# A change to a kernel

A Trainium2 kernel in Tile for eight cores. Each change is traced through the code before it is run; then its result is given, and at the end why.

## The inputs

From the reference program:

~~~python
D_MODEL = 1024
BATCH = 1
SEQ = 256
DEPTH = 1
HEAD_DIM = D_MODEL // 16
N_FOX_HEADS = 8
N_MOBA_HEADS = 8
FOX_WIDTH = N_FOX_HEADS * HEAD_DIM
MOBA_WIDTH = N_MOBA_HEADS * HEAD_DIM
IN_COLS = 3 * FOX_WIDTH + N_FOX_HEADS + 3 * MOBA_WIDTH + 2 * D_MODEL
Q_BLOCK = 128
MOBA_BLOCK = 256
MOBA_TOPK = 3
MOBA_Q_CHUNK = 32
PEER_HEADS = 8
PEER_N_KEYS = 128
PEER_N_EXPERTS = PEER_N_KEYS * PEER_N_KEYS
PEER_TOPK = 16
PEER_QUERY_DIM = 256
PEER_HALF = PEER_QUERY_DIM // 2
PEER_TOKEN_CHUNK = 128
EPS = 1e-6
NEG = -1e30
kernel_name = "hybrid_fox_moba_peer_adaln_block"
_drawn_inputs = setup_float32
def setup_float32(seed: int = 0) -> dict:
    key = jax.random.key(0)
    ks = jax.random.split(key, 20)
    D = D_MODEL
    nrm = lambda k, shape, s: jax.random.normal(k, shape, jnp.float32) * s
    return {
        "x": nrm(ks[0], (BATCH, SEQ, D), 1.0),
        "c": nrm(ks[1], (BATCH, D), 1.0),
        "w_ada": nrm(ks[2], (DEPTH, D, 6 * D), D ** -0.5),
        "b_ada": nrm(ks[3], (DEPTH, 6 * D), 0.02),
        "norm1_g": 1.0 + nrm(ks[4], (DEPTH, D), 0.05),
        "w_in": nrm(ks[5], (DEPTH, D, IN_COLS), D ** -0.5),
        "b_fgate": jnp.linspace(1.0, 4.0, N_FOX_HEADS, dtype=jnp.float32)[None, :] + nrm(ks[6], (DEPTH, N_FOX_HEADS), 0.1),
        "fox_q_g": 1.0 + nrm(ks[7], (DEPTH, HEAD_DIM), 0.05),
        "fox_k_g": 1.0 + nrm(ks[8], (DEPTH, HEAD_DIM), 0.05),
        "moba_q_g": 1.0 + nrm(ks[9], (DEPTH, HEAD_DIM), 0.05),
        "moba_k_g": 1.0 + nrm(ks[10], (DEPTH, HEAD_DIM), 0.05),
        "w_up_fox": nrm(ks[11], (DEPTH, FOX_WIDTH, D), FOX_WIDTH ** -0.5),
        "w_up_moba": nrm(ks[12], (DEPTH, MOBA_WIDTH, D), MOBA_WIDTH ** -0.5),
        "w_out": nrm(ks[13], (DEPTH, D, D), D ** -0.5),
        "norm2_g": 1.0 + nrm(ks[14], (DEPTH, D), 0.05),
        "w_peer_q": nrm(ks[15], (DEPTH, D, PEER_HEADS * PEER_QUERY_DIM), D ** -0.5),
        "peer_sub_keys": nrm(ks[16], (DEPTH, PEER_HEADS, 2, PEER_N_KEYS, PEER_HALF), PEER_HALF ** -0.5),
        "peer_u": nrm(ks[17], (DEPTH, PEER_N_EXPERTS, D), D ** -0.5),
        "peer_v": nrm(ks[18], (DEPTH, PEER_N_EXPERTS, D), (PEER_HEADS * PEER_TOPK) ** -0.5),
    }
def setup_float32(seed=0):
    import zlib
    import numpy as np
    out = dict(_drawn_inputs(seed))
    spreads = {}
    factors = {'b_ada': 3.555,
     'norm1_g': 3.81,
     'fox_q_g': 8.0,
     'fox_k_g': 8.0,
     'moba_q_g': 8.0,
     'moba_k_g': 8.0,
     'norm2_g': 7.963}
    for name, (base, spread) in spreads.items():
        noise = np.random.default_rng([zlib.crc32(name.encode()), seed]).standard_normal(out[name].shape)
        drawn = base * np.exp(spread * noise) if base else spread * noise
        out[name] = jnp.asarray(drawn.astype(out[name].dtype))
    for name, factor in factors.items():
        out[name] = (out[name] * factor).astype(out[name].dtype)
    return out
def setup_inputs():
    return {k: jnp.asarray(v).astype(jnp.bfloat16) for k, v in setup_float32(0).items()}
~~~

## The kernel

This version passes the check below. Parts that the changes do not touch are left out, as marked.

~~~python
import concourse.bass as bass
from concourse import mybir
F32 = mybir.dt.float32
BF = mybir.dt.bfloat16
U32 = mybir.dt.uint32
AL = mybir.AluOpType
ACT = mybir.ActivationFunctionType
AX = mybir.AxisListType
GROUPS = [list(range(8))]
ALL = ("core_a", "core_b", "hbm")
def input_shard_spec():
    return {
        "c": (None, ALL),
        "w_ada": (None, ALL, None),
        "w_up_fox": (None, None, ALL),
        "w_up_moba": (None, None, ALL),
        "w_out": (None, ALL, None),
        "b_fgate": (None, ALL),
        "w_peer_q": (None, None, ALL),
        "peer_sub_keys": (None, ALL, None, None, None),
        "peer_u": (None, ALL, None),
        "peer_v": (None, ALL, None),
    }
def kernel(tc, ins, outs):
    nc = tc.nc
    P = nc.gpsimd
    def dep(later, earlier, sync=True):
        cls = mybir.DependencyClass.Sync if sync else mybir.DependencyClass.NoSync
        tc.add_manual_dep(later.ins, earlier.ins.name, mybir.DependencyInfo(cls, mybir.DependencyReason.DATA),
                          reason="order")
    class InOrder:
        def __init__(self, engine):
            self.engine, self.last = engine, None
        def __getattr__(self, name):
            f = getattr(self.engine, name)
            if name in ("partition_id", "dma_start"):
                return f
            def call(*a, **k):
                i = f(*a, **k)
                if self.last is not None:
                    dep(i, self.last, sync=False)
                self.last = i
                return i
            return call
    V, S, T = InOrder(nc.vector), InOrder(nc.scalar), InOrder(nc.tensor)
    mm = T.matmul
    def exchange(dst, src, pat, kind, **how):
        with tc.collective(replica_groups=GROUPS, shared_outs=[dst], sems=1) as cc:
            (r,) = cc.sems
            inc = cc.remote_dma_broadcast_einops(dst, src, remote_sem=r, **{kind: pat}, **how)
            cc.wait_inc(r, inc, acquire=[dst])
    def gather(dst, src):
        exchange(dst, src, "R p f -> S p R f", "repeat")
    def alltoall(dst, src):
        exchange(dst, src, "R p S f -> S p R f", "rearrange")
    with tc.sbuf_pool(name="sb", bufs=1) as sb, tc.psum_pool(name="ps", bufs=6) as psp, \
            tc.psum_pool(name="pr", bufs=2) as psr:
        shared = {"wa2": "s2", "wt": "s2", "wa1": "s3", "gs0": "s3", "xr": "s4", "gs1": "s4",
                  "junk": "s5", "h2": "s5", "hh": "s6", "oa0": "s6", "hl": "s7", "oa1": "s7", "wg": "s8", "ob0": "s8",
                  "wi": "s9", "ob1": "s9", "ya": "s10", "y0_s": "s10", "xo_s": "s11", "y0_r": "s11"}
        def tile(name, shape, dt=F32):
            return sb.tile(shape, dt, name=name, tag=shared.get(name, name))
        def bank(name, dt=F32, pool=psp):
            n = 512 if dt == F32 else 1024
            return pool.tile([128, n], dt, name=name, tag="bank")
        last_act = [S.preload_act_table_set("natural_log_exp_and_others")]
        def act(*a, **k):
            i = S.activation(*a, **k)
            dep(i, last_act[0], sync=False)
            return i
        def switch(name, prev):
            i = S.preload_act_table_set(name)
            dep(i, prev, sync=False)
            last_act[0] = i
            return i
        win = ins["w_in"][0]
        last_load = []
        def load(out, in_, after=None):
            i = nc.sync.dma_start(out=out, in_=in_)
            if last_load:
                dep(i, last_load[-1], sync=False)
            last_load.append(i)
            if after is not None:
                dep(i, after)
            return i
        cc_ = tile("cc", [128, 1], BF)
        S.dma_start(out=cc_[:], in_=ins["c"][0].rearrange("(p o) -> p o", o=1))
        vec = tile("vec", [64, 128], BF)
        S.dma_start(out=vec[0:8, :], in_=ins["norm1_g"][0].rearrange("(k p) -> k p", p=128))
        S.dma_start(out=vec[8:16, :], in_=ins["norm2_g"][0].rearrange("(k p) -> k p", p=128))
        S.dma_start(out=vec[16:64, :], in_=ins["b_ada"][0].rearrange("(k p) -> k p", p=128))
        brow = tile("brow", [128, 1], BF)
        V.memset(brow[:], 0.0)
        xr = tile("xr", [128, 2, 1024], BF)
        load(xr[:, 0], ins["x"][0, 0:128])
# ... lines 96 to 98 left out
        pidv = V.partition_id()
        wi = tile("wi", [128, 8, 385], BF)
        def load_wi(j, o, after=None):
            return load(wi[:, :, j * 64:(j + 1) * 64],
                        win[:, bass.ds(pid * 64 + o, 64)].rearrange("(k p) c -> p k c", p=128), after)
        for j, o in enumerate((0, 1544)):
# ... lines 105 to 107 left out
        V.memset(ones_w[:], 1.0)
        def warm(n):
            pw_ = bank("warm", pool=psr)
            for i in range(n):
                mm(pw_[:, 0:256], ones_w[:, 0:128], ones_w[:], start=True, stop=True)
        warm(18)
        ones_b = tile("ones_b", [128, 128], BF)
        ident = tile("ident", [128, 128], BF)
        V.memset(ones_b[:], 1.0)
        P.affine_select(out=ident[:], in_=ones_b[:], pattern=[[1, 128]], base=0, channel_multiplier=-1,
                        compare_op=AL.is_equal, fill=0.0)
        slopes = tile("slopes", [128, 8])
# ... lines 120 to 122 left out
        kpos = tile("kpos", [1, 256])
        P.iota(kpos[:], pattern=[[1, 256]], base=0, channel_multiplier=0, allow_small_or_imprecise_dtypes=True)
        P.memset(alib[:], 0.0)
        eps = tile("eps", [128, 1])
# ... lines 127 to 131 left out
        V.tensor_scalar(alib[0:1, :], kpos[:], slopes[0:1, bass.ds(pidv, 1)], None, AL.mult)
        ones_f = tile("ones_f", [128, 128])
        P.memset(ones_f[:], 1.0)
        identf = tile("identf", [128, 128])
        P.affine_select(out=identf[:], in_=ones_f[:], pattern=[[1, 128]], base=0, channel_multiplier=-1,
                        compare_op=AL.is_equal, fill=0.0)
        tri = tile("tri", [128, 256])
        P.memset(tri[:, 128:256], 1.0)
        P.affine_select(out=tri[:, 0:128], in_=ones_f[:], pattern=[[1, 128]], base=0, channel_multiplier=-1,
                        compare_op=AL.is_ge, fill=0.0)
        ec = tile("ec", [128, 1])
        act(ec[:], cc_[:], ACT.Exp, scale=-1.0)
        V.tensor_scalar_add(ec[:], ec[:], 1.0)
        V.reciprocal(ec[:], ec[:])
        V.tensor_tensor(ec[:], ec[:], cc_[:], AL.mult)
        sc = tile("sc", [128, 2], BF)
        V.tensor_copy(sc[:, 0:1], ec[:])
        V.tensor_tensor(sc[:, 1:2], ec[:], sc[:, 0:1], AL.subtract)
        def modulation(name, w, n, between=None):
            pm = bank(f"pm{name}")
            for j in range(n):
                if between and j == 24:
                    between()
                mm(pm[:, 2 * j:2 * j + 2], w[:, j * 128:(j + 1) * 128], sc[:], start=(j == 0), stop=(j == n - 1))
            mp = tile(f"mp{name}", [128, n])
            i_ = V.tensor_reduce(mp[:], pm[:, 0:2 * n].rearrange("p (j two) -> p j two", two=2), AX.X, AL.add)
            mg = tile(f"mg{name}", [128, 8, n])
            gather(mg[:], mp[:])
            return mg, i_
        def total(name, mg, n):
            m = tile(f"m{name}", [128, n])
            V.tensor_reduce(m[:], mg[:].rearrange("p r j -> p j r"), AX.X, AL.add)
            return m
        junk = tile("junk", [128, 1024], BF)
        rst = tile("rst", [128, 2])
        xn = {}
        dgh = [tile(f"dgh{b}", [128, 128], BF) for b in range(2)]
        dgl = [tile(f"dgl{b}", [128, 128], BF) for b in range(2)]
        def rms(b):
            o = slice(b, b + 1)
            act(junk[:], xr[:, b], ACT.Square, accum_out=rst[:, o])
            act(rst[:, o], rst[:, o], ACT.Ln, scale=1.0 / 1024, bias=eps[:])
            return act(rst[:, o], rst[:, o], ACT.Exp, scale=-0.5)
        def diagonal_high(b):
            V.tensor_scalar(dgh[b][:], ident[:], rst[:, b:b + 1], None, AL.mult)
        def diagonal_low(b):
            V.scalar_tensor_tensor(dgl[b][:], ident[:], rst[:, b:b + 1], dgh[b][:], AL.mult, AL.subtract)
        def diagonal_pool(b):
            dg = tile("dg", [128, 128])
            P.tensor_scalar(dg[:], ident[:], rst[:, b:b + 1], None, AL.mult)
            P.tensor_copy(dgh[b][:], dg[:])
            P.tensor_tensor(dgl[b][:], dg[:], dgh[b][:], AL.subtract)
        def scaled(b, ks, name):
            px = bank(name)
            for i, k in enumerate(ks):
                for n_, dg in ((0, dgh[b]), (1, dgl[b])):
                    mm(px[:, i * 128:(i + 1) * 128], xr[:, b, k * 128:(k + 1) * 128], dg[:], start=(n_ == 0), stop=(n_ == 1))
                xn[b, k] = px[:, i * 128:(i + 1) * 128]
        rms0 = rms(0)
        small_loads = [S.dma_start(out=brow[0:1, :], in_=ins["b_fgate"][:, :])]
        for row, lo, nm in ((0, 0, "fox_q_g"), (0, 64, "moba_q_g"), (1, 0, "fox_k_g"), (1, 64, "moba_k_g")):
            small_loads.append(S.dma_start(out=gvec[row:row + 1, lo:lo + 64], in_=ins[nm][:, :]))
        for i_ in small_loads:
            dep(i_, rms0, sync=False)
        diagonal_high(0)
        ms1, mod_mm = modulation("1", wa1, 16)
        diagonal_low(0)
        scaled(0, (0, 1), "px00")
        scaled(0, (4, 5), "px01")
        negm = tile("negm", [128, 128], BF)
        zer = tile("zer", [128, 128])
        P.memset(zer[:], 0.0)
        P.affine_select(out=negm[:], in_=zer[:], pattern=[[-1, 128]], base=0, channel_multiplier=1,
                        compare_op=AL.is_ge, fill=-1e30)
        iota = tile("iota", [128, 128, 8], BF)
        iok = tile("iok", [128, 16, 16], BF)
        P.iota(iota[:], pattern=[[1, 128], [0, 8]], base=0, channel_multiplier=0, allow_small_or_imprecise_dtypes=True)
        P.iota(iok[:], pattern=[[0, 16], [1, 16]], base=0, channel_multiplier=0, allow_small_or_imprecise_dtypes=True)
        pvt = bank("pvt", BF)
        T.transpose(pvt[:, 0:64], vec[0:64, :], ident[0:64, 0:64])
        vt = tile("vt", [128, 64])
        V.tensor_copy(vt[:], pvt[:, 0:64])
        bvt = vt[:, 16:64]
        scaled(0, (2, 3), "px02")
        scaled(0, (6, 7), "px03")
        warm(6)
        gg = tile("gg", [128, 1])
        def gains():
            pgt = bank("pgt", BF, pool=psr)
            T.transpose(pgt[:, 0:2], gvec[:], ident[0:2, 0:2])
            V.tensor_copy(gt[:], pgt[:, 0:2])
            V.tensor_tensor(gg[:], gt[:, 0:1], gt[:, 1:2], AL.mult)
        gt = tile("gt", [128, 2])
        load_wi(2, 512, after=mod_mm)
        load_wi(3, 2056)
        load(wi[:, :, 384:385], win[:, bass.ds(pid + 1536, 1)].rearrange("(k p) c -> p k c", p=128))
        for j, o in ((4, 1024), (5, 2568)):
            load_wi(j, o)
        load(xr[:, 1], ins["x"][0, 128:256])
        m1 = total("1", ms1, 16)
        a1 = tile("a1", [128, 8])
        sh1 = tile("sh1", [128, 8])
        bhl = tile("bhl", [128, 8, 2], BF)
        V.tensor_tensor(a1[:], m1[:, 8:16], bvt[:, 8:16], AL.add)
        V.scalar_tensor_tensor(a1[:], a1[:], 1.0, vt[:, 0:8], AL.add, AL.mult)
        hh = tile("hh", [128, 2, 8, 128], BF)
        hl = tile("hl", [128, 2, 8, 128], BF)
        def split(b, ks=(0, 4, 2, 6, 1, 5, 3, 7)):
            for k in ks:
                act(hh[:, b, k, :], xn[b, k], ACT.Copy, scale=a1[:, k:k + 1])
                V.scalar_tensor_tensor(hl[:, b, k, :], xn[b, k], a1[:, k:k + 1], hh[:, b, k, :], AL.mult, AL.subtract)
        P.tensor_tensor(sh1[:], m1[:, 0:8], bvt[:, 0:8], AL.add)
        P.tensor_copy(bhl[:, :, 0], sh1[:])
        P.tensor_tensor(bhl[:, :, 1], sh1[:], bhl[:, :, 0], AL.subtract)
        split(0)
        uT = tile("uT", [128, 8, 2048], BF)
        wg = tile("wg", [128, 8, 2, 128], BF)
        for j in range(2):
            load(wg[:, :, j, :], win[:, bass.ds(pid * 128 + 3080 + j * 1024, 128)].rearrange("(k p) c -> p k c", p=128))
        wup = tile("wup", [128, 8, 128], BF)
        load(wup[0:64], ins["w_up_fox"][0].rearrange("(h p) c -> p h c", p=64))
        load(wup[64:128], ins["w_up_moba"][0].rearrange("(h p) c -> p h c", p=64))
        wo = tile("wo", [128, 1024], BF)
        xw = tile("xw", [32, 1024], BF)
        wa2 = tile("wa2", [128, 4096], BF)
        kr = tile("kr", [128, 2, 128], BF)
        wq = tile("wq", [128, 8, 256], BF)
        vv = tile("vv", [128, 16, 1024], BF)
        def load_v(i, after=None, src="peer_v"):
            return load(vv[:, 2 * i:2 * i + 2, :],
                        ins[src][0, i * 256:(i + 1) * 256, :].rearrange("(a p) d -> p a d", p=128), after)
        load(wa2[:], ins["w_ada"][0, :, 2048:6144])
        bcol = tile("bcol", [128, 3])
        fsum = tile("fsum", [128, 1])
        fpr = tile("fpr", [128, 8])
        def qk_bias():
            pbias = bank("pbias", pool=psr)
            for j in range(2):
                for k in range(8):
                    mm(pbias[:, 2 * j:2 * j + 2], wi[:, k, j * 128:(j + 1) * 128], bhl[:, k, :],
                       start=(j == 0 and k == 0), stop=(j == 1 and k == 7))
            V.tensor_reduce(bcol[:, 0:2], pbias[:, 0:4].rearrange("p (j two) -> p j two", two=2), AX.X, AL.add)
        def value_bias():
            pvb = bank("pvb")
            for k in range(8):
                mm(pvb[:, 0:2], wi[:, k, 256:384], bhl[:, k, :], start=(k == 0), stop=(k == 7))
            return lambda: V.tensor_reduce(bcol[:, 2:3], pvb[:, 0:2], AX.X, AL.add)
        def forget_bias():
            V.tensor_tensor(fpr[:], sh1[:], wi[:, :, 384], AL.mult)
            V.tensor_reduce(fsum[:], fpr[:], AX.X, AL.add)
        qkn = tile("qkn", [128, 2, 256])
        qkb = tile("qkb", [128, 2, 256])
        sqk = tile("sqk", [128, 2, 256], BF)
        rqk = tile("rqk", [128, 2, 256])
        vs = tile("vs", [128, 2, 128], BF)
        fz = tile("fz", [128, 2])
        fa = tile("fa", [128, 2])
        lf = tile("lf", [128, 2])
        pz, pv = {}, {}
        def project_qk(b, between=(), order=None):
            between = dict(between)
            pz[b] = bank(f"pz{b}")
            ks = (0, 4, 2, 6, 1, 5, 3, 7)
            order = order or [(k, j) for k in ks for j in range(2)]
            for n, (k, j) in enumerate(order):
                for h_ in (hh, hl):
                    mm(pz[b][:, j * 128:(j + 1) * 128], wi[:, k, j * 128:(j + 1) * 128], h_[:, b, k, :],
                       start=(n == 0 and h_ is hh), stop=(n == 15 and h_ is hl))
                if n in between:
                    between[n]()
        def project_f(b):
            pv[b] = bank(f"pv{b}")
            mm(pv[b][:, 128:129], ones_f[:], fsum[:], start=True, stop=False)
            mm(pv[b][:, 128:129], ones_b[:], brow[:], start=False, stop=False)
            for h_ in (hh, hl):
                for k in range(8):
                    mm(pv[b][:, 128:129], h_[:, b, k, :], wi[:, k, 384:385], start=False, stop=(h_ is hl and k == 7))
        def project_v(b):
            for k in range(8):
                mm(pv[b][:, 0:128], hh[:, b, k, :], wi[:, k, 256:384], start=(k == 0), stop=(k == 7))
        def squares(b):
            for j in range(2):
                act(sqk[:, b, j * 128:(j + 1) * 128], pz[b][:, j * 128:(j + 1) * 128], ACT.Square, bias=bcol[:, j:j + 1])
        def biased(b):
            V.tensor_scalar(qkb[:, b, 0:128], pz[b][:, 0:128], bcol[:, 0:1], gg[:, 0:1], AL.add, AL.mult)
            V.tensor_scalar(qkb[:, b, 128:256], pz[b][:, 128:256], bcol[:, 1:2], None, AL.add)
        def normalise(b):
            pn = bank(f"pn{b}", pool=psr)
            mm(pn[:, 0:256], bones[:], sqk[:, b], start=True, stop=True)
            return pn
        def rsqrt(b, pn, between=None):
            act(rqk[:, b], pn[:, 0:256], ACT.Ln, scale=1.0 / 64, bias=eps[:])
            if between:
                between()
            act(rqk[:, b], rqk[:, b], ACT.Exp, scale=-0.5)
        def scale_qk(b):
            V.tensor_tensor(qkn[:, b], qkb[:, b], rqk[:, b], AL.mult)
        def forget_in(b):
            o = slice(b, b + 1)
            V.tensor_copy(fz[:, o], pv[b][:, 128:129])
            V.scalar_tensor_tensor(fa[:, o], fz[:, o], -1.0, fz[:, o], AL.mult, AL.min)
            V.tensor_scalar(fz[:, o], fz[:, o], 0.0, 8.0, AL.min, AL.mult)
        def forget_exp(b):
            o = slice(b, b + 1)
            act(fa[:, o], fa[:, o], ACT.Exp)
        def forget_ln(b):
            o = slice(b, b + 1)
            act(fa[:, o], fa[:, o], ACT.Ln, bias=1.0)
        def forget_out(b):
            o = slice(b, b + 1)
            V.scalar_tensor_tensor(lf[:, o], fa[:, o], 8.0, fz[:, o], AL.mult, AL.subtract)
        def forget(b):
            forget_in(b)
            forget_exp(b)
            forget_ln(b)
            forget_out(b)
        pb = tile("pb", [128, 2, 384], BF)
        pe = tile("pe", [128, 2, 384])
        pt = tile("pt", [128, 2, 384], BF)
        y_own = tile("y_own", [128, 2, 128], BF)
        ya = tile("ya", [128, 2, 8, 128], BF)
        rz = tile("rz", [128, 2, 2])
        pss = {}
        def scores(q):
            n = (128, 256)[q]
            pss[q] = [bank(f"s{q}{h}", pool=psp if q else psr)[:, 0:n] for h in range(2)]
            def causal(first):
                for h in range(2):
                    mm(pss[q][h][:, n - 128:n], ident[:], negm[:], start=first, stop=False)
            if q == 0:
                causal(True)
            mm(pss[q][1], ones_b[:], alib[:, 0:n], start=(q == 1), stop=False)
            mm(pss[q][0], lf[:, 0:1].to_broadcast([128, 128]), tri[:, 0:n], start=(q == 1), stop=False)
            if q:
                mm(pss[q][0][:, 128:256], lf[:, 1:2].to_broadcast([128, 128]), tri[:, 0:128], start=False, stop=False)
                causal(False)
            for h in range(2):
                r_ = slice(64 * h, 64 * h + 64)
                for kb in range(q + 1):
                    mm(pss[q][h][:, kb * 128:(kb + 1) * 128], qkn[r_, q, 0:128], qkn[r_, kb, 128:256],
                       start=False, stop=(kb == q))
        def softmax(q):
            c0, n = ((0, 128), (128, 256))[q]
            mx = tile(f"mx{q}", [128, 2])
            nm = tile(f"nm{q}", [128, 2])
            zs = tile(f"zs{q}", [128, 2])
            for h in range(2):
                V.tensor_reduce(mx[:, h:h + 1], pss[q][h], AX.X, AL.max)
                V.tensor_scalar(nm[:, h:h + 1], mx[:, h:h + 1], -0.125, None, AL.mult)
                i_ = act(pe[:, h, c0:c0 + n], pss[q][h], ACT.Exp, scale=0.125, bias=nm[:, h:h + 1],
                         accum_out=zs[:, h:h + 1])
            for h in range(2):
                V.reciprocal(rz[:, q, h:h + 1], zs[:, h:h + 1])
                V.tensor_scalar(pb[:, h, c0:c0 + n], pe[:, h, c0:c0 + n], rz[:, q, h:h + 1], None, AL.mult)
            return i_
        def turn(q):
            c0, n = ((0, 128), (128, 256))[q]
            ptp = bank(f"ptp{q}", BF)
            ptv = ptp[:, 0:2 * n].rearrange("p (h c) -> p h c", h=2)
            for h in range(2):
                for c in range(0, n, 128):
                    T.transpose(ptv[:, h, c:c + 128], pb[:, h, c0 + c:c0 + c + 128], ident[:])
            V.tensor_copy(pt[:, :, c0:c0 + n], ptv)
        def values(q):
            c0 = (0, 128)[q]
            py = bank(f"py{q}")
            for h in range(2):
                r_ = slice(64 * h, 64 * h + 64)
                for kb in range(q + 1):
                    mm(py[r_, 0:128], vs[:, kb, r_], pt[:, h, c0 + kb * 128:c0 + (kb + 1) * 128],
                       start=(kb == 0), stop=(kb == q))
            i_ = V.tensor_scalar(y_own[:, q], py[:, 0:128], bcol[:, 2:3], None, AL.add)
            gather(ya[:, q], y_own[:, q])
            return i_
        put = {}
        def turn_u(e):
            put[e] = bank(f"ut{e}", BF)
            for k in range(8):
                T.transpose(put[e][:, k * 128:(k + 1) * 128], vv[:, e, k * 128:(k + 1) * 128], ident[:])
        def keep_u(e, copy):
            return copy(uT[:, :, e * 128:(e + 1) * 128], put[e][:].rearrange("p (k c) -> p k c", k=8))
        def transpose_u(e, copy=None):
            turn_u(e)
            return keep_u(e, copy or S.copy)
        sg = tile("sg", [128, 2, 256])
        gb = tile("gb", [128, 2])
        def gate_bias():
            pgb = bank("pgb")
            for j in range(2):
                for k in range(8):
                    mm(pgb[:, 2 * j:2 * j + 2], wg[:, k, j, :], bhl[:, k, :], start=(j == 0 and k == 0), stop=(j == 1 and k == 7))
            return lambda: V.tensor_reduce(gb[:], pgb[:, 0:4].rearrange("p (j two) -> p j two", two=2), AX.X, AL.add)
        def gates(b):
            pg = bank(f"pg{b}")
            for j in range(2):
                for k in range(8):
                    mm(pg[:, j * 128:(j + 1) * 128], wg[:, k, j, :], hh[:, b, k, :], start=(j == 0 and k == 0),
                       stop=(j == 1 and k == 7))
            return pg
        def gate_sums(b, pg, j):
            V.tensor_scalar(sg[:, b, j * 128:(j + 1) * 128], pg[:, j * 128:(j + 1) * 128], gb[:, j:j + 1], -40.0,
                            AL.add, AL.max)
        def sigmoid_acts(b):
            act(sg[:, b], sg[:, b], ACT.Exp, scale=-1.0)
            act(sg[:, b], sg[:, b], ACT.Ln, bias=1.0)
            return act(sg[:, b], sg[:, b], ACT.Exp, scale=-1.0)
        def sigmoids(b, pg):
            for j in range(2):
                gate_sums(b, pg, j)
            return sigmoid_acts(b)
        mxa = tile("mxa", [128, 2, 256])
        mix = tile("mix", [128, 2, 128], BF)
# ... lines 444 to 455 left out
        def bc(ap):
            return ap.unsqueeze(2).to_broadcast([128, 8, 16])
        def sum_over_cores(name, rec):
            pr_ = bank(name)
            for r in range(8):
                i_ = mm(pr_[:, 0:128], ident[:], rec[:, r, :], start=(r == 0), stop=(r == 7))
            return pr_[:, 0:128], i_
        mix_done = []
        pus = {}
        def mixer_up(b):
            pus[b] = [bank(f"pu{b}{j}") for j in range(2)]
            for j in range(2):
                for h in range(8):
                    i_ = mm(pus[b][j][:, 0:128], wup[64 * j:64 * j + 64, h, :], ya[64 * j:64 * j + 64, b, h, :],
                            start=(h == 0), stop=(h == 7))
            return i_
        def mixer_gate(b):
            for j in range(2):
                V.tensor_tensor(mxa[:, b, j * 128:(j + 1) * 128], sg[:, b, j * 128:(j + 1) * 128], pus[b][j][:, 0:128], AL.mult)
            mix_done.append(V.tensor_tensor(mix[:, b], mxa[:, b, 0:128], mxa[:, b, 128:256], AL.add))
        def mixer_out(b):
            for g in range(2):
                po = bank(f"xo{b}{g}")
                for i in range(4):
                    d = 4 * g + i
                    mm(po[:, i * 128:(i + 1) * 128], wo[:, d * 128:(d + 1) * 128], mix[:, b], start=True, stop=True)
                i_ = (V.tensor_copy if g else S.copy)(xo_s[:, b, :, 4 * g:4 * g + 4, :].rearrange("p s i t -> p i s t"),
                                                      po[:].rearrange("p (i s t) -> p i s t", i=4, s=8))
            alltoall(xo_r[:, b], xo_s[:, b].rearrange("p s i t -> p s (i t)"))
            return i_
        def residual(b):
            red, first = sum_over_cores(f"xor{b}", xo_r[:, b])
            V.tensor_tensor(x2[:, b], red.rearrange("p (k t) -> p k t", k=8), bc(gate1), AL.mult)
            V.tensor_tensor(x2[:, b], x2[:, b], xo[:, b], AL.add)
            act(sq2[:, b], x2[:, b], ACT.Square)
            V.tensor_tensor(xa2[:, b], x2[:, b], bc(a2[:]), AL.mult)
            x2f = x2[:, b].rearrange("p k t -> p (k t)")
            P.tensor_copy(x2p[:, b, 0], x2f)
            P.tensor_tensor(x2p[:, b, 1], x2f, x2p[:, b, 0], AL.subtract)
            return first
        def second_norm(b, between=()):
            between = list(between)
            ps2 = bank(f"ssq2{b}")
            for k in range(8):
                mm(ps2[:, 0:16], ones_b[:], sq2[:, b, k, :], start=(k == 0), stop=(k == 7))
            r_ = rs2[:, b]
            if b == 0:
                act(r_, ps2[:, 0:16], ACT.Ln, scale=1.0 / 1024, bias=eps[:])
                act(r_, r_, ACT.Exp, scale=-0.5)
            else:
                steps = [lambda: V.tensor_scalar(ms2_[:], ps2[:, 0:16], 1.0 / 1024, 1e-6, AL.mult, AL.add),
                         lambda: V.tensor_scalar(nw[:].bitcast(U32), ms2_[:].bitcast(U32), 1, None, AL.logical_shift_right),
                         lambda: V.tensor_scalar(r_.bitcast(U32), nw[:].bitcast(U32), -1.0, float(0x5F3759DF), AL.mult, AL.add)]
                steps += [lambda: V.tensor_tensor(nw[:], r_, r_, AL.mult),
                          lambda: V.scalar_tensor_tensor(nw[:], nw[:], -0.5, ms2_[:], AL.mult, AL.mult),
                          lambda: V.scalar_tensor_tensor(r_, nw[:], 1.5, r_, AL.add, AL.mult)] * 2
                for step in steps:
                    step()
                    if between:
                        between.pop(0)()
            V.tensor_tensor(xa2[:, b], xa2[:, b], r_.unsqueeze(1).to_broadcast([128, 8, 16]), AL.mult)
            if between:
                between.pop(0)()
            done = V.tensor_tensor(h2o[:, b], xa2[:, b], bc(shift2), AL.add)
            gather(h2[:, b], h2o[:, b].rearrange("p k t -> p (k t)"))
            for step in between:
                step()
            return done
        xo = tile("xo", [128, 2, 8, 16])
        kT = tile("kT", [128, 256], BF)
        def own_tokens():
            pw = bank("pw", BF)
            for k in range(8):
                T.transpose(pw[:, k * 32:(k + 1) * 32], xw[:, k * 128:(k + 1) * 128], ident[0:32, 0:32])
            V.tensor_copy(xo[:].rearrange("p b k t -> p k b t"), pw[:, 0:256].rearrange("p (k b t) -> p k b t", k=8, b=2))
        def keys():
            pk_ = bank("pkt", BF)
            for a in range(2):
                T.transpose(pk_[:, a * 128:(a + 1) * 128], kr[:, a, :], ident[:])
            V.tensor_copy(kT[:], pk_[:, 0:256])
# ... lines 536 to 554 left out
        def query(b):
            pq[b] = bank(f"pqq{b}")
            for half in range(2):
                for k in range(8):
                    mm(pq[b][:, half * 128:(half + 1) * 128], wq[:, k, half * 128:(half + 1) * 128], h2v[:, b, k],
                       start=(k == 0), stop=(k == 7))
        def query_keep(b, copy):
            return copy(qT[:, :, b * 128:(b + 1) * 128], pq[b][:, 0:256].rearrange("p (h t) -> p h t", h=2))
        def query_scores(b):
            psc = bank(f"psc{b}", pool=psr)
            for half in range(2):
                mm(psc[:, half * 128:(half + 1) * 128], qT[:, half, b * 128:(b + 1) * 128],
                   kT[:, half * 128:(half + 1) * 128], start=True, stop=True)
            return psc
        def route(b, psc):
            route_top(b, psc)
            route_rest(b)
# ... lines 572 to 589 left out
        def route_top(b, psc):
            for step in top_steps(b, psc):
                step()
        def rest_steps(b):
            cv_ = cand[:, b].rearrange("p a c -> p (a c)")
            wc = tile(f"wc{b}", [128, 256])
            return [
# ... lines 597 to 600 left out
                lambda: V.max(tv[:, b, 8:16], wc[:]),
                lambda: act(gx[:, b], tv[:, b], ACT.Tanh, scale=0.5, bias=nv[:, b:b + 1]),
                lambda: V.max_index(tp[:, b, 0:8], tv[:, b, 0:8], cv_),
                lambda: V.max_index(tp[:, b, 8:16], tv[:, b, 8:16], wc[:]),
# ... lines 605 to 619 left out
        def route_rest(b):
            for step in rest_steps(b):
                step()
        sent = {}
        def send_routes(b):
            ppk = bank(f"ppk{b}", pool=psr)
            for v_ in range(3):
                T.transpose(ppk[0:16, v_ * 128:(v_ + 1) * 128], pkk[:, b, v_, :], identf[:])
            sent[b] = S.copy(pkT[:, b].rearrange("p v t -> p (v t)"), ppk[0:16, 0:384])
            exchange(pr[:, b], pkT[:, b], "R k v (S t) -> S (R k) v t", "rearrange")
        gr = tile("gr", [128, 2, 8, 16, 16], BF)
        oas, obs, gss, dens = {}, {}, {}, {}
        def one_hot(b, v_, g, dst):
            V.tensor_tensor(dst[:, g], pr[:, b, v_, 8 * g:8 * g + 8].unsqueeze(1).to_broadcast([128, 128, 8]), iota[:],
                            AL.is_equal)
        def one_hots(b):
            oa = oas[b] = tile(f"oa{b}", [128, 2, 128, 8], BF)
            ob = obs[b] = tile(f"ob{b}", [128, 2, 128, 8], BF)
            prf = prfs[b] = tile(f"prf{b}", [128, 8])
            V.tensor_copy(prf[:], pr[:, b, 2, 8:16])
            one_hot(b, 1, 1, ob)
            for t in range(8):
                act(ob[:, 1, :, t], ob[:, 1, :, t], ACT.Copy, scale=prf[:, t:t + 1])
            one_hot(b, 1, 0, ob)
            one_hot(b, 0, 0, oa)
            V.tensor_tensor(ob[:, 0], ob[:, 0], pr[:, b, 2, 0:8].unsqueeze(1).to_broadcast([128, 128, 8]), AL.mult)
            one_hot(b, 0, 1, oa)
        prfs = {}
        def densify(b, h, copies):
            if h == 0:
                gss[b] = tile(f"gs{b}", [128, 128, 16], BF)
            oa, ob, gs = oas[b], obs[b], gss[b]
            for j, copy in enumerate(copies):
                g = 2 * h + j
                pgm = bank(f"pgm{b}{g}")
                pgv = pgm[:].rearrange("p (i t) -> p i t", t=4)
                for t in range(4):
                    mm(pgv[:, :, t], ob[:, h, :, 4 * j + t], oa[:, h, :, 4 * j + t], start=True, stop=True)
                dens[b] = copy(gs[:, :, 4 * g:4 * g + 4], pgv)
            if h:
                alltoall(gr[:, b].rearrange("p r i t -> p r (i t)"), gs[:].rearrange("p (s i) t -> p s (i t)", s=8))
# ... lines 661 to 663 left out
        def half_a(b, g, half):
            if half == 0:
                pas[b, g] = bank(f"pa{b}{g}")
            pa = pas[b, g]
            for i in (2 * half, 2 * half + 1):
                e = 4 * g + i
                for k in range(8):
                    i_ = mm(pa[:, i * 128:(i + 1) * 128], uT[:, k, e * 128:(e + 1) * 128], h2v[:, b, k],
                            start=(k == 0), stop=(k == 7))
            return i_
        def gelu(b, g):
            return act(ga[:, b, 4 * g:4 * g + 4].rearrange("p e t -> p (e t)"), pas[b, g][:], ACT.Gelu_apprx_tanh)
        def experts_a(b, g):
            half_a(b, g, 0)
            half_a(b, g, 1)
            return gelu(b, g)
        def weigh(b, es=(0, 4, 8, 12)):
            for e in es:
                V.tensor_tensor(wt[:, b, e:e + 4, :].rearrange("p e (r t) -> p e r t", r=8),
                                ga[:, b, e:e + 4].rearrange("p e (r t) -> p e r t", r=8),
                                gr[:, b, :, e:e + 4, :].rearrange("p r e t -> p e r t"), AL.mult)
        orow, pys = {}, {}
        def experts_y(b, ks, e0, e1):
            n = len(ks)
            if e0 == 0:
                pys[b, ks[0]] = bank(f"yo{b}{ks[0]}")
            py_ = pys[b, ks[0]]
            for e in range(e0, e1):
                for i, d in enumerate(ks):
                    mm(py_[:, i * 128:(i + 1) * 128], vv[:, e, d * 128:(d + 1) * 128], wt[:, b, e, :],
                       start=(e == 0 and i == 0), stop=(e == 15 and i == n - 1))
        def keep_y(b, ks, dst, at, engine):
            n = len(ks)
            v = pys[b, ks[0]][:, 0:n * 128]
            if engine is V:
                return V.tensor_tensor(dst[:, :, at:at + n, :].rearrange("p s i t -> p i s t"),
                                v.rearrange("p (i s t) -> p i s t", i=n, s=8),
                                gate2[:, ks[0]:ks[0] + n].unsqueeze(2).unsqueeze(3).to_broadcast([128, n, 8, 16]), AL.mult)
            else:
                for i, k in enumerate(ks):
                    act(dst[:, :, at + i, :], v[:, i * 128:(i + 1) * 128].rearrange("p (s t) -> p s t", s=8), ACT.Copy,
                        scale=gate2[:, k:k + 1])
        def buffers(name, n):
            return tile(f"{name}_s", [128, 8, n, 16], BF), tile(f"{name}_r", [128, 8, n * 16], BF)
        def send_y(bufs):
            alltoall(bufs[1][:], bufs[0][:].rearrange("p s i t -> p s (i t)"))
        def rows_y(b, k0, n, rec, dst, p0=0):
            m = n * 16
            po = bank(f"yor{b}{k0}")[p0:p0 + m, 0:128]
            for c in range(2):
                mm(po, x2p[:, b, c, k0 * 16:k0 * 16 + m], ident[:], start=(c == 0), stop=False)
            for r in range(8):
                mm(po, rec[:, r, :], ident[:], start=False, stop=(r == 7))
            V.tensor_copy(dst[p0:p0 + m, :], po)
        def emit(name, b, row, k0, n, after=None):
            oall = tile(f"oall{name}", [128, n * 128], BF)
            exchange(oall[:], row, "R (i t) d -> S (R t) (i d)", "repeat", sizes={"t": 16})
            i_ = nc.sync.dma_start(out=outs[0][0, b * 128:(b + 1) * 128, k0 * 128:(k0 + n) * 128], in_=oall[:])
            if after is not None:
                dep(i_, after)
        def values_copy(b):
            (V.tensor_copy if b else S.copy)(vs[:, b], pv[b][:, 0:128])
        order = [(k, 0) for k in (0, 4, 2, 6, 1)] + [(k, 1) for k in (0, 4, 2, 6, 1)]
        order += [(k, j) for k in (5, 3, 7) for j in range(2)]
        project_qk(0, {0: lambda: warm(2), 2: lambda: warm(1), 3: lambda: warm(1), 4: qk_bias}, order)
        forget_bias()
        project_f(0)
        squares(0)
        gains()
        pn0 = normalise(0)
        forget_in(0)
        rsqrt(0, pn0, lambda: forget_exp(0))
        forget_ln(0)
        biased(0)
        warm(3)
        project_v(0)
        keep_value_bias = value_bias()
        warm(2)
        forget_out(0)
        scale_qk(0)
        keep_value_bias()
        rms(1)
        scores(0)
        pg0 = gates(0)
        keep_bias = gate_bias()
        softmax(0)
        keep_bias()
        warm(3)
        values_copy(0)
        diagonal_pool(1)
        gate_sums(0, pg0, 0)
        turn(0)
        gate_sums(0, pg0, 1)
        ya0 = values(0)
        scaled(1, (0, 1, 2, 3), "px10")
        scaled(1, (4, 5, 6, 7), "px11")
        sigmoid_acts(0)
        load(wo[:], ins["w_out"][0], ya0)
        for b in range(2):
            load(xw[b * 16:(b + 1) * 16, :], ins["x"][0, bass.ds(pid * 16 + b * 128, 16)])
        split(1, (0, 4))
        warm(3)
        ms2, mp2 = modulation("2", wa2, 32)
        load_v(0, mp2, "peer_u")
        split(1, (2,))
        mixer_up(0)
        mixer_gate(0)
        warm(4)
        m2 = total("2", ms2, 32)
        V.tensor_tensor(m2[:], m2[:], bvt[:, 16:48], AL.add)
        split(1, (6,))
        xo_done = mixer_out(0)
        load_v(1, xo_done, "peer_u")
        load_v(2, xo_done, "peer_u")
        split(1, (1, 5, 3, 7))
        gate1, shift2, scale2, gate2 = (m2[:, 8 * i:8 * i + 8] for i in range(4))
        a2 = tile("a2", [128, 8])
        V.scalar_tensor_tensor(a2[:], scale2, 1.0, vt[:, 8:16], AL.add, AL.mult)
        own_tokens()
        project_qk(1, {9: lambda: turn_u(0)})
        keep_u(0, S.copy)
        squares(1)
        turn_u(1)
        keep_u(1, V.tensor_copy)
        residual(0)
        project_f(1)
        pn1 = normalise(1)
        biased(1)
        forget_in(1)
        h2a = second_norm(0)
        load_v(3, h2a, "peer_u")
        load(wq[:], ins["w_peer_q"][0].rearrange("(k p) c -> p k c", p=128))
        load(kr[:], ins["peer_sub_keys"][0, 0].rearrange("a n c -> n a c"))
        turn_u(2)
        rsqrt(1, pn1, lambda: forget_exp(1))
        forget_ln(1)
        forget_out(1)
        scale_qk(1)
        keep_u(2, V.tensor_copy)
        turn_u(3)
        keep_u(3, S.copy)
        project_v(1)
        values_copy(1)
        scores(1)
        softmax(1)
        pg1 = gates(1)
        turn_u(4)
        keep_u(4, S.copy)
        half_a(0, 0, 0)
        turn(1)
        gate_sums(1, pg1, 0)
        gate_sums(1, pg1, 1)
        half_a(0, 0, 1)
        ya1 = values(1)
        load_v(4, ya1, "peer_u")
        load_v(5, None, "peer_u")
        switch("gelu_apprx_tanh_and_others", sigmoid_acts(1))
        turn_u(5)
        keep_u(5, V.tensor_copy)
        keys()
        query(0)
        query_keep(0, V.tensor_copy)
        turn_u(6)
        keep_u(6, S.copy)
        gelu(0, 0)
        mixer_up(1)
        mixer_gate(1)
        psc0 = query_scores(0)
        top = top_steps(0, psc0)
        half_a(0, 1, 0)
        for _ in range(3):
            top.pop(0)()
        xo1 = mixer_out(1)
        load_v(6, xo1, "peer_u")
        load_v(7, None, "peer_u")
        turn_u(7)
        keep_u(7, S.copy)
        turn_u(8)
        keep_u(8, S.copy)
        half_a(0, 1, 1)
        gelu(0, 1)
        for step in top:
            step()
        rest = rest_steps(0)
        for _ in range(5):
            rest.pop(0)()
        turn_u(9)
        keep_u(9, S.copy)
        xor1 = residual(1)
        load_v(0, xor1)
        load_v(1)
        turn_u(10)
        keep_u(10, S.copy)
        half_a(0, 2, 0)
        turn_u(11)
        for _ in range(3):
            rest.pop(0)()
        keep_u(11, V.tensor_copy)
        h2b = second_norm(1, rest[:3])
        turn_u(12)
        keep_u(12, S.copy)
        half_a(0, 2, 1)
        gelu(0, 2)
        turn_u(13)
        keep_u(13, S.copy)
        turn_u(14)
        half_a(0, 3, 0)
        keep_u(14, S.copy)
        load_v(2, h2b)
        load_v(3)
        for step in rest[3:]:
            step()
        turn_u(15)
        keep_u(15, S.copy)
        query(1)
        query_keep(1, S.copy)
        send_routes(0)
        psc1 = query_scores(1)
        load_v(4, half_a(1, 0, 0))
        load_v(5)
        load_v(6)
        load_v(7)
        route_top(1, psc1)
        half_a(0, 3, 1)
        gelu(0, 3)
        half_a(1, 0, 1)
        gelu(1, 0)
        one_hots(0)
        half_a(1, 1, 0)
        half_a(1, 1, 1)
        densify(0, 0, (S.copy, S.copy))
        half_a(1, 2, 0)
        rest = rest_steps(1)
        for _ in range(6):
            rest.pop(0)()
        densify(0, 1, (S.copy, S.copy))
        gelu(1, 1)
        half_a(1, 2, 1)
        gelu(1, 2)
        for step in rest:
            step()
        weigh(0)
        half_a(1, 3, 0)
        half_a(1, 3, 1)
        send_routes(1)
        gelu(1, 3)
        lo, hi = (0, 1, 2, 3), (4, 5, 6, 7)
        y0, y1, y2, y3 = buffers("y0", 8), buffers("y1", 4), buffers("y2", 2), buffers("y3", 2)
        orow0 = tile("orow0", [128, 128], BF)
        orow1 = tile("orow1", [64, 128], BF)
        orow2 = tile("orow2", [64, 128], BF)
        one_hots(1)
        experts_y(0, lo, 0, 14)
        densify(1, 0, (S.copy, S.copy))
        experts_y(0, lo, 14, 16)
        densify(1, 1, (S.copy, V.tensor_copy))
        keep_y(0, lo, y0[0], 0, S)
        experts_y(0, hi, 0, 16)
        weigh(1)
        keep_y(0, hi, y0[0], 4, S)
        send_y(y0)
        experts_y(1, lo, 0, 11)
        rows_y(0, 0, 8, y0[1], orow0)
        experts_y(1, lo, 11, 16)
        y1_done = keep_y(1, lo, y1[0], 0, V)
        emit("0", 0, orow0[:], 0, 8, after=y1_done)
        send_y(y1)
        experts_y(1, (4, 5), 0, 14)
        rows_y(1, 0, 4, y1[1], orow1)
        experts_y(1, (4, 5), 14, 16)
        keep_y(1, (4, 5), y2[0], 0, V)
        send_y(y2)
        emit("1", 1, orow1[:], 0, 4)
        experts_y(1, (6, 7), 0, 14)
        rows_y(1, 4, 2, y2[1], orow2)
        experts_y(1, (6, 7), 14, 16)
        keep_y(1, (6, 7), y3[0], 0, V)
        send_y(y3)
        rows_y(1, 6, 2, y3[1], orow2, 32)
        emit("2", 1, orow2[:], 4, 4)
~~~

## The check

Each version is built for the chip and then run in the instruction-level simulator with its race detector on. The run must end, and the outputs must be finite and agree with the reference within bounds. A version can fail by a data race, a semaphore race, a deadlock, NaN or inf, wrong values, a read of memory that it has not written, or a refusal by the build. The simulator fills memory that was never written with NaN and refuses most reads of bytes that still belong to an earlier tile. Tile gives a tile its slot at its first write; tiles of one tag take their slots in the order in which the code first writes them, while other ready work may be reordered; a deadlock over slots is found when the kernel is built.

## Change 1, to the kernel above

~~~diff
--- before.py
+++ after.py
@@ -238,8 +238,12 @@
         hl = tile("hl", [128, 2, 8, 128], BF)
         def split(b, ks=(0, 4, 2, 6, 1, 5, 3, 7)):
             for k in ks:
-                act(hh[:, b, k, :], xn[b, k], ACT.Copy, scale=a1[:, k:k + 1])
-                V.scalar_tensor_tensor(hl[:, b, k, :], xn[b, k], a1[:, k:k + 1], hh[:, b, k, :], AL.mult, AL.subtract)
+                split_high(b, k)
+                split_low(b, k)
+        def split_high(b, k):
+            act(hh[:, b, k, :], xn[b, k], ACT.Copy, scale=a1[:, k:k + 1])
+        def split_low(b, k):
+            V.scalar_tensor_tensor(hl[:, b, k, :], xn[b, k], a1[:, k:k + 1], hh[:, b, k, :], AL.mult, AL.subtract)
         P.tensor_tensor(sh1[:], m1[:, 0:8], bvt[:, 0:8], AL.add)
         P.tensor_copy(bhl[:, :, 0], sh1[:])
         P.tensor_tensor(bhl[:, :, 1], sh1[:], bhl[:, :, 0], AL.subtract)
@@ -299,6 +303,23 @@
                        start=(n == 0 and h_ is hh), stop=(n == 15 and h_ is hl))
                 if n in between:
                     between[n]()
+        def qk_part(b, ks, first=False, last=False):
+            if first:
+                pz[b] = bank(f"pz{b}")
+            for k in ks:
+                for h_ in (hh, hl):
+                    for j in range(2):
+                        mm(pz[b][:, j * 128:(j + 1) * 128], wi[:, k, j * 128:(j + 1) * 128], h_[:, b, k, :],
+                           start=(first and k == ks[0] and h_ is hh and j == 0),
+                           stop=(last and k == ks[-1] and h_ is hl and j == 1))
+        def project_fv(b):
+            pv[b] = bank(f"pv{b}")
+            for k in range(8):
+                mm(pv[b][:, 0:129], hh[:, b, k, :], wi[:, k, 256:385], start=(k == 0), stop=False)
+            for k in range(8):
+                mm(pv[b][:, 128:129], hl[:, b, k, :], wi[:, k, 384:385], start=False, stop=False)
+            mm(pv[b][:, 128:129], ones_f[:], fsum[:], start=False, stop=False)
+            mm(pv[b][:, 128:129], ones_b[:], brow[:], start=False, stop=True)
         def project_f(b):
             pv[b] = bank(f"pv{b}")
             mm(pv[b][:, 128:129], ones_f[:], fsum[:], start=True, stop=False)
@@ -747,66 +768,71 @@
         pg0 = gates(0)
         keep_bias = gate_bias()
         softmax(0)
+        values_copy(0)
         keep_bias()
-        warm(3)
-        values_copy(0)
         diagonal_pool(1)
         gate_sums(0, pg0, 0)
+        scaled(1, (0, 1, 2, 3), "px10")
         turn(0)
+        scaled(1, (4, 5, 6, 7), "px11")
         gate_sums(0, pg0, 1)
+        for k in range(4):
+            split_high(1, k)
         ya0 = values(0)
-        scaled(1, (0, 1, 2, 3), "px10")
-        scaled(1, (4, 5, 6, 7), "px11")
-        sigmoid_acts(0)
         load(wo[:], ins["w_out"][0], ya0)
         for b in range(2):
             load(xw[b * 16:(b + 1) * 16, :], ins["x"][0, bass.ds(pid * 16 + b * 128, 16)])
-        split(1, (0, 4))
-        warm(3)
+        split_high(1, 4)
+        split_high(1, 5)
+        for k in range(6):
+            split_low(1, k)
+        sigmoid_acts(0)
+        split_high(1, 6)
+        split_high(1, 7)
+        qk_part(1, (0, 1, 2, 3), first=True)
         ms2, mp2 = modulation("2", wa2, 32)
         load_v(0, mp2, "peer_u")
-        split(1, (2,))
+        qk_part(1, (4, 5))
+        split_low(1, 6)
+        split_low(1, 7)
         mixer_up(0)
+        qk_part(1, (6, 7), last=True)
         mixer_gate(0)
-        warm(4)
         m2 = total("2", ms2, 32)
         V.tensor_tensor(m2[:], m2[:], bvt[:, 16:48], AL.add)
-        split(1, (6,))
+        gate1, shift2, scale2, gate2 = (m2[:, 8 * i:8 * i + 8] for i in range(4))
         xo_done = mixer_out(0)
         load_v(1, xo_done, "peer_u")
         load_v(2, xo_done, "peer_u")
-        split(1, (1, 5, 3, 7))
-        gate1, shift2, scale2, gate2 = (m2[:, 8 * i:8 * i + 8] for i in range(4))
+        squares(1)
         a2 = tile("a2", [128, 8])
         V.scalar_tensor_tensor(a2[:], scale2, 1.0, vt[:, 8:16], AL.add, AL.mult)
         own_tokens()
-        project_qk(1, {9: lambda: turn_u(0)})
-        keep_u(0, S.copy)
-        squares(1)
-        turn_u(1)
-        keep_u(1, V.tensor_copy)
-        residual(0)
-        project_f(1)
+        project_fv(1)
         pn1 = normalise(1)
         biased(1)
         forget_in(1)
+        rsqrt(1, pn1, lambda: forget_exp(1))
+        forget_ln(1)
+        forget_out(1)
+        scale_qk(1)
+        pg1 = gates(1)
+        turn_u(0)
+        keep_u(0, S.copy)
+        residual(0)
+        turn_u(1)
         h2a = second_norm(0)
         load_v(3, h2a, "peer_u")
         load(wq[:], ins["w_peer_q"][0].rearrange("(k p) c -> p k c", p=128))
         load(kr[:], ins["peer_sub_keys"][0, 0].rearrange("a n c -> n a c"))
-        turn_u(2)
-        rsqrt(1, pn1, lambda: forget_exp(1))
-        forget_ln(1)
-        forget_out(1)
-        scale_qk(1)
-        keep_u(2, V.tensor_copy)
-        turn_u(3)
-        keep_u(3, S.copy)
-        project_v(1)
+        keep_u(1, S.copy)
         values_copy(1)
         scores(1)
+        turn_u(2)
+        turn_u(3)
         softmax(1)
-        pg1 = gates(1)
+        keep_u(2, S.copy)
+        keep_u(3, V.tensor_copy)
         turn_u(4)
         keep_u(4, S.copy)
         half_a(0, 0, 0)
@@ -913,12 +939,12 @@
         orow1 = tile("orow1", [64, 128], BF)
         orow2 = tile("orow2", [64, 128], BF)
         one_hots(1)
-        experts_y(0, lo, 0, 14)
+        experts_y(0, lo, 0, 16)
         densify(1, 0, (S.copy, S.copy))
-        experts_y(0, lo, 14, 16)
+        experts_y(0, hi, 0, 2)
         densify(1, 1, (S.copy, V.tensor_copy))
         keep_y(0, lo, y0[0], 0, S)
-        experts_y(0, hi, 0, 16)
+        experts_y(0, hi, 2, 16)
         weigh(1)
         keep_y(0, hi, y0[0], 4, S)
         send_y(y0)
~~~

### Trace

1. The diff, hunk by hunk.
 - `split` is divided into `split_high` (ScalarE, writes `hh`) and `split_low` (VectorE, writes `hl`); operands are unchanged.
 - New `qk_part` accumulates into `pz[b]` in pieces. New `project_fv` fills `pv[b]` columns 0:129 in one bank.
 - The middle schedule: the `warm` calls go, `values_copy(0)` moves up, and `scaled(1)` moves around `turn(0)`. `split(1)` is spread out, `sigmoid_acts(0)` moves down, and `qk_part(1)` goes around `modulation` and `mixer_up(0)`. `squares(1)`, `project_fv(1)`, `rsqrt(1)` and `gates(1)` move ahead of `residual(0)`, and `turn_u(0..3)` move. All use the "ps" (6) and "pr" (2) bank slots.
 - The tail: `experts_y(0, hi)` is cut at 2, and its first part goes between the two `densify(1, …)` calls.

2. Do the split helpers exist before their first call? `split(0)` is called after the `sh1`/`bhl` lines, below both new definitions. For each k, `split_high` precedes `split_low`. `a1` is written by VectorE before that. Closed.

3. Does `qk_part` accumulate properly? Trip 1: `first=True`, k=0, `hh`, j=0 has start=True and clears the whole bank's bits on four quadrants. Next, j=1 writes columns 128:256 with start=False on clear bits, so it overwrites. A middle trip, k=4 `hl`, adds. The last, k=7 `hl` j=1, stops. Could an interposed group disturb it? `pm2`, `pu00` and `pu01` are other tiles, hence other banks, and the Trainium skill's PSUM page limits a start's clearing to the output's bank. Each of eight k values appears once: (0,1,2,3), (4,5), (6,7). Closed.

4. Does `project_fv` compute the same sums? k=0 writes `[128,129]` with start=True, from `hh[:, b, 0, :]` and `wi[:, 0, 256:385]`; the last column, 384, exists in a 385-wide tile. k=1..7 add to both the values and the forget column. Eight `hl` products, the `fsum` product and the `brow` product then add to column 128 only. These are the terms of `project_f` plus `project_v`, in another order. Columns 0:128 get no stop of their own; the skill's PSUM page says `last_mm` behaves like flag zero on the chip. The bank does close with stop=True at its last matmul before the reads of `forget_in` and `values_copy`. The output, 129 fp32, fits 512. Closed.

5. Are the block-1 operands written before they are read? `scaled(1)` reads `xr[:, 1]` (loaded earlier) and `dgh[1]`, `dgl[1]`, written by `diagonal_pool(1)`, printed just above it. `px10` holds k=0..3 and `px11` k=4..7. `split_high(1, 0..3)` reads `px10`; 4 to 7 read `px11`. The first `qk_part` needs `hl` 0..3, written by the `split_low` loop over 0..5. The second needs 4 and 5, from the same loop. The third needs 6 and 7, written before `mixer_gate(0)`. `project_fv(1)` follows all of them. Closed.

6. Can bank slots deadlock around `turn(0)`? TensorE first writes, in order, `pg0`, `pgb`, `px10`, `ptp0`, `px11`, `py0`, with `pv0` already live. That is seven on six slots. `pgb` is freed by `keep_bias`, on VectorE, ahead of any later TensorE result. `pv0` is freed by `values_copy(0)` on ScalarE, straight after the softmax exponents. Neither waits on `py0`, so the seventh gets its slot. Closed.

7. The same question around `mixer_up(0)`: `px10`, `px11`, `pz1`, `pm2`, `pu00`, `pu01` make six. `pg0`, `ptp0` and `py0` must go first. `gate_sums(0, pg0, 1)`, the `pt` copy and the `y_own` add free them, all on VectorE before `split_low(1, 0)`. `pm2`'s reduce comes before `split_low(1, 6)`. Then `xo00` needs a slot: `px10` and `px11` end at `split_low(1, 7)`, which needs only `split_high(1, 7)`, on ScalarE after `sigmoid_acts(0)`. No reader waits for `xo00`. Closed.

8. `pg1` is now held from before `residual(0)` to `gate_sums(1, pg1, 1)`. Does this fill the pool? First writes after it are `ut0`, `xor0`, `ut1`, `ssq20`, with `pv1` and `pg1` live: six. `s11` needs one freed: `ut0` by `S.copy`, `xor0` by a VectorE multiply, both earlier than the scores. `s10`, `ut2` and `ut3` follow: `ssq20` ends at the Ln, `ut1` at `keep_u(1, S.copy)`, `pv1` at `values_copy(1)`, which is a VectorE copy since b=1. Held then: `pg1`, `s10`, `s11`, `ut2`, `ut3`, and `ut4` as sixth. `pa00` waits for one of these; the softmax exponents free `s10` and `s11` without TensorE. `ptp1` and `py1` follow with `pg1` and `pa00` long-lived: four in all, and the `ut4` copy precedes `turn(1)`'s needs. Closed.

9. Do the engine chains cross? V, S and T each follow printed order. TensorE at `normalise(1)` waits for `squares(1)` on ScalarE, which waits for `mixer_out(0)`'s `S.copy`, whose matmuls are earlier on TensorE. `rsqrt(1)` reads `fa` through `forget_exp`, and VectorE's `forget_in(1)` is printed first. `scores(1)` reads `qkn` from `scale_qk(1)` and `lf` from `forget_out(1)`, both printed first. `mixer_up(0)` waits for the gather of `ya[:, 0]`, whose source is `y_own`, earlier on VectorE. `pn1` in "pr" waits only for `s00`/`s01`, freed by softmax(0). No backward edge results.

10. Loads: `load_v(1)` and `load_v(2)` wait on `xo_done`; `turn_u(2..4)` come after `mixer_out(0)`. `turn_u(0)` and `turn_u(1)` use `load_v(0)`, after `mp2`. The order of the exchanges stays `ya0`, `m2`, `xo0`, `h2`, `ya1`. Names `gate1` and `shift2` are bound before `residual(0)` and `second_norm(0)`, `xo` before `residual(0)`. Closed.

11. Shared SBUF tags: `hh`/`oa0`, `hl`/`oa1`, `xr`/`gs1`, `wi`/`ob1`, `wg`/`ob0`. Last reads of the first members are now at or before `gates(1)`, far ahead of `one_hots(0)`. `junk` is last written in `rms(1)`, before `h2`. Closed.

12. Tail: `experts_y(0, lo, 0, 16)` leaves `yo00` held until `keep_y`; `yo04` opens at e=0 through `experts_y(0, hi, 0, 2)` and resumes at e=2, so 0..15 appear once and stop falls on e=15. With `pgm10` to `pgm13` that is exactly six; the `pa` banks were all read by gelus before this, and the first two `pgm` copies do not wait on anything behind them. `weigh(0)` has already written `wt[:, 0]`. Closed.

13. Left-out lines, `rest_steps` and `top_steps` among them, are untouched by the moves and decide nothing here.

14. No fault survives. The riskiest new access is the early `pg1`, holding a slot through `scores(1)` and `turn_u(2..4)`; the softmax exponents, which need no later TensorE work, close it. The forecast is a pass, with slot pressure as the remaining doubt.

Verdict before the run: it passes the check (chance of passing: 88 in 100).

### Result

The version passed the check.

## Why change 1 passed

A near version read memory that it had not written, or went out of bounds:

~~~text
concourse.bass_interp.WorkerFailure: Worker process crashed during simulation: 1 (exit code 1), 2 (exit code 1), 3 (exit code 1), 4 (exit code 1), 5 (exit code 1), 6 (exit code 1), 7 (exit code 1), 8 (exit code 1)
Worker 1 raised RuntimeError: Attempt to read data for sbuf tensor vs_323 (id: 63) accessed memory that's uninitialized
(The other workers' errors are in this exception's `raised`, and on stderr.)
~~~

From that version to this one:

~~~diff
--- before.py
+++ after.py
@@ -769,4 +769,5 @@
         keep_bias = gate_bias()
         softmax(0)
+        values_copy(0)
         keep_bias()
         diagonal_pool(1)
~~~

The change takes out the old `warm(3)` / `values_copy(0)` pair after `keep_bias()`, so block 0's half of `vs` depends on the one `values_copy(0)` that now stands after `softmax(0)`. That call runs `S.copy` from `pv[0][:, 0:128]`, which `project_v(0)` filled, into `vs[:, 0]`. It is printed before `values(0)`, whose `mm(py[r_, 0:128], vs[:, kb, r_], ...)` reads it with kb=0, and before `values(1)`, which reads kb=0 and kb=1.

The near version differs by that single line. There `vs[:, 0]` had no writer: the other call, `values_copy(1)`, fills only `vs[:, 1]`. All eight workers crashed, and worker 1 raised "Attempt to read data for sbuf tensor vs_323 (id: 63) accessed memory that's uninitialized"; the first reader is likely the kb=0 matmul of `values(0)`. The rule comes from the check: a version can fail by a read of memory that it has not written, as the matmul's read of `vs` did here.

The other moves hold too: `qk_part` takes each of eight k once with one start, and `experts_y(0, hi, 0, 2)` then `2, 16` cover e 0 to 15 once.

On a chip. No chip run of this version is shown, and a pass in the simulator leaves that open.

The trace in hindsight. The forecast was right. Step 6 decided the nearest risk only in passing: it used `values_copy(0)` to free `pv0`, and did not ask who writes `vs[:, 0]` before `values(0)`. Its count of seven tiles on six slots holds: `pz0` and `pvb` were written earlier in the same pool, but all their readers are printed before `gates(0)`. Two smaller statements are wrong without harm. Step 1 lists `squares(1)` among the calls that move ahead of `residual(0)`, but it stood ahead of that call before the change too. Step 7 lets both `px10` and `px11` end at `split_low(1, 7)`, but `px10` holds only k=0..3 and ends at `split_low(1, 3)`. The pass settles the trace's slot doubt for the build.

To carry over. When a change moves the only copy that fills a buffer, find that copy in the new order and check that it is printed before each matmul that reads the buffer, slice by slice.
